# A change to a kernel

A Trainium2 kernel in Tile. Each change is traced through the code before it is run; then its result is given, and at the end why.

## The reference

~~~python
import math
import jax, jax.numpy as jnp
from jax import lax
import numpy as np
D_MODEL = 1024
BATCH = 1
SEQ = 1024
DEPTH = 1
HEAD_DIM = 64
MIX_WIDTH = D_MODEL
ATTN_WIDTH = MIX_WIDTH // 2
FOURIER_WIDTH = MIX_WIDTH - ATTN_WIDTH
N_FOURIER_GROUPS = FOURIER_WIDTH // HEAD_DIM
N_Q_HEADS = ATTN_WIDTH // HEAD_DIM
Q_PER_KV = 4
N_KV_HEADS = N_Q_HEADS // Q_PER_KV
KV_WIDTH = N_KV_HEADS * HEAD_DIM
IN_PROJ_WIDTH = FOURIER_WIDTH + ATTN_WIDTH + 2 * KV_WIDTH
WINDOW = 128
BLOCK = 128
N_BUCKETS = 32
MAX_DISTANCE = 128
N_EXPERTS = 16
CAPACITY_FACTOR = 2
D_EXPERT = 1024
N_ADA = 6
EPS = 1e-6
kernel_name = "hybrid_fourier_window_gqa_ec_moe_block"
def rmsnorm(x, g):
    xf = x.astype(jnp.float32)
    y = xf * lax.rsqrt(jnp.mean(xf * xf, axis=-1, keepdims=True) + EPS)
    return (y * g.astype(jnp.float32)).astype(x.dtype)
def t5_bucket(rel):
    half = N_BUCKETS // 2
    max_exact = half // 2
    ret = jnp.where(rel > 0, half, 0)
    n = jnp.abs(rel)
    nf = jnp.maximum(n, 1).astype(jnp.float32)
    large = max_exact + (jnp.log(nf / max_exact) / math.log(MAX_DISTANCE / max_exact)
                         * (half - max_exact)).astype(jnp.int32)
    large = jnp.minimum(large, half - 1)
    return ret + jnp.where(n < max_exact, n, large)
def fourier_mix(u, w_f, b_f):
    B, S, _ = u.shape
    ug = u.reshape(B, S, N_FOURIER_GROUPS, HEAD_DIM).astype(jnp.float32)
    mixed = jnp.fft.fft2(ug, axes=(1, 3), norm="ortho").real.astype(u.dtype)
    y = jnp.einsum('bsgc,gcd->bsgd', mixed, w_f) + b_f
    return y.reshape(B, S, FOURIER_WIDTH)
def windowed_gqa(q, k, v, rel_bias, sink):
    B, S = q.shape[:2]
    nb = S // BLOCK
    span = BLOCK + 2 * WINDOW
    pad = ((0, 0), (WINDOW, WINDOW), (0, 0), (0, 0))
    kp = jnp.pad(k, pad)
    vp = jnp.pad(v, pad)
    rel = jnp.arange(span)[None, :] - WINDOW - jnp.arange(BLOCK)[:, None]
    bias = rel_bias[t5_bucket(rel)].astype(jnp.float32)
    bias = bias.transpose(2, 0, 1).reshape(N_KV_HEADS, Q_PER_KV, BLOCK, span)
    band = jnp.abs(rel) <= WINDOW
    sink_l = sink.astype(jnp.float32).reshape(N_KV_HEADS, Q_PER_KV, 1, 1)
    scale = HEAD_DIM ** -0.5
    def one_block(i):
        start = i * BLOCK
        qb = lax.dynamic_slice_in_dim(q, start, BLOCK, axis=1)
        kb = lax.dynamic_slice_in_dim(kp, start, span, axis=1)
        vb = lax.dynamic_slice_in_dim(vp, start, span, axis=1)
        kpos = start - WINDOW + jnp.arange(span)
        valid = band & ((kpos >= 0) & (kpos < S))[None, :]
        logits = jnp.einsum('bqkrd,bjkd->bkrqj', qb, kb).astype(jnp.float32) * scale + bias
        logits = jnp.where(valid, logits, -jnp.inf)
        m = jnp.maximum(jnp.max(logits, axis=-1, keepdims=True), sink_l)
        p = jnp.exp(logits - m)
        denom = jnp.sum(p, axis=-1, keepdims=True) + jnp.exp(sink_l - m)
        return jnp.einsum('bkrqj,bjkd->bqkrd', (p / denom).astype(vb.dtype), vb)
    outs = lax.map(one_block, jnp.arange(nb))
    return outs.transpose(1, 0, 2, 3, 4, 5).reshape(B, S, ATTN_WIDTH)
def expert_choice_moe(h, w_router, w_gate, w_up, w_down):
    B, S, D = h.shape
    cap = CAPACITY_FACTOR * S // N_EXPERTS
    aff = jax.nn.softmax(jnp.einsum('bsd,de->bse', h, w_router).astype(jnp.float32), axis=-1)
    g, idx = lax.top_k(aff.transpose(0, 2, 1), cap)
    xin = jax.vmap(lambda hb, ib: hb[ib])(h, idx)
    a = jnp.einsum('becd,edf->becf', xin, w_gate)
    u = jnp.einsum('becd,edf->becf', xin, w_up)
    y = jnp.einsum('becf,efd->becd', jax.nn.silu(a) * u, w_down)
    y = y * g[..., None].astype(y.dtype)
    return jax.vmap(lambda yb, ib: jnp.zeros((S, D), yb.dtype)
                    .at[ib.reshape(-1)].add(yb.reshape(-1, D)))(y, idx)
def setup_inputs(seed: int = 0) -> dict:
    key = jax.random.key(seed)
    ks = jax.random.split(key, 18)
    f32 = jnp.float32
    nrm = lambda k, shape, s: jax.random.normal(k, shape, f32) * s
    L, D = DEPTH, D_MODEL
    return {
        "x": nrm(ks[0], (BATCH, SEQ, D), 1.0),
        "c": nrm(ks[1], (BATCH, D), 1.0),
        "rel_bias": nrm(ks[2], (N_BUCKETS, N_Q_HEADS), 0.5),
        "w_ada": nrm(ks[3], (L, D, N_ADA * D), 0.5 * D ** -0.5),
        "b_ada": nrm(ks[4], (L, N_ADA * D), 0.02),
        "norm_mix_g": 1.0 + nrm(ks[5], (L, D), 0.02),
        "norm_ffn_g": 1.0 + nrm(ks[6], (L, D), 0.02),
        "w_in": nrm(ks[7], (L, D, IN_PROJ_WIDTH), D ** -0.5),
        "w_fourier": nrm(ks[8], (L, N_FOURIER_GROUPS, HEAD_DIM, HEAD_DIM), HEAD_DIM ** -0.5),
        "b_fourier": nrm(ks[9], (L, N_FOURIER_GROUPS, HEAD_DIM), 0.02),
        "q_norm_g": 1.0 + nrm(ks[10], (L, HEAD_DIM), 0.02),
        "k_norm_g": 1.0 + nrm(ks[11], (L, HEAD_DIM), 0.02),
        "sink": nrm(ks[12], (L, N_Q_HEADS), 1.0),
        "w_out": nrm(ks[13], (L, MIX_WIDTH, D), MIX_WIDTH ** -0.5),
        "w_router": nrm(ks[14], (L, D, N_EXPERTS), D ** -0.5),
        "w_gate": nrm(ks[15], (L, N_EXPERTS, D, D_EXPERT), D ** -0.5),
        "w_up": nrm(ks[16], (L, N_EXPERTS, D, D_EXPERT), D ** -0.5),
        "w_down": nrm(ks[17], (L, N_EXPERTS, D_EXPERT, D), D_EXPERT ** -0.5),
    }
def reference(x, c, rel_bias, w_ada, b_ada, norm_mix_g, norm_ffn_g, w_in, w_fourier,
              b_fourier, q_norm_g, k_norm_g, sink, w_out, w_router, w_gate, w_up, w_down):
    B, S, _ = x.shape
    split_cols = [FOURIER_WIDTH, FOURIER_WIDTH + ATTN_WIDTH, FOURIER_WIDTH + ATTN_WIDTH + KV_WIDTH]
    c_act = jax.nn.silu(c)
    for l in range(DEPTH):
        mod = jnp.einsum('bd,de->be', c_act, w_ada[l]) + b_ada[l]
        sh1, sc1, g1, sh2, sc2, g2 = [m[:, None, :] for m in jnp.split(mod, N_ADA, axis=-1)]
        h = rmsnorm(x, norm_mix_g[l]) * (1.0 + sc1) + sh1
        proj = jnp.einsum('bsd,de->bse', h, w_in[l])
        u_f, q, k, v = jnp.split(proj, split_cols, axis=-1)
        q = rmsnorm(q.reshape(B, S, N_KV_HEADS, Q_PER_KV, HEAD_DIM), q_norm_g[l])
        k = rmsnorm(k.reshape(B, S, N_KV_HEADS, HEAD_DIM), k_norm_g[l])
        v = v.reshape(B, S, N_KV_HEADS, HEAD_DIM)
        y_f = fourier_mix(u_f, w_fourier[l], b_fourier[l])
        y_a = windowed_gqa(q, k, v, rel_bias, sink[l])
        mixed = jnp.einsum('bse,ed->bsd', jnp.concatenate([y_f, y_a], axis=-1), w_out[l])
        x = x + g1 * mixed
        h2 = rmsnorm(x, norm_ffn_g[l]) * (1.0 + sc2) + sh2
        x = x + g2 * expert_choice_moe(h2, w_router[l], w_gate[l], w_up[l], w_down[l])
    return x
_drawn_inputs = setup_inputs
def setup_inputs(seed=0):
    import zlib
    import numpy as np
    out = dict(_drawn_inputs(seed))
    spreads = {}
    factors = {'rel_bias': 4.848,
     'b_ada': 3.583,
     'norm_mix_g': 8.0,
     'norm_ffn_g': 8.0,
     'b_fourier': 8.0,
     'q_norm_g': 8.0,
     'k_norm_g': 8.0,
     'sink': 8.0}
    for name, (base, spread) in spreads.items():
        noise = np.random.default_rng([zlib.crc32(name.encode()), seed]).standard_normal(out[name].shape)
        drawn = base * np.exp(spread * noise) if base else spread * noise
        out[name] = __import__('jax').numpy.asarray(drawn.astype(out[name].dtype))
    for name, factor in factors.items():
        out[name] = (out[name] * factor).astype(out[name].dtype)
    return out
~~~

## The kernel

This version passes the check below. Parts that the changes do not touch are left out, as marked.

~~~python
import math
from contextlib import ExitStack
import numpy as np
import concourse.bass as bass
import concourse.tile as tile
from concourse import mybir
from concourse._compat import with_exitstack
F32 = mybir.dt.float32
F32R = mybir.dt.float32r
BF = mybir.dt.bfloat16
I32 = mybir.dt.int32
AF = mybir.ActivationFunctionType
OP = mybir.AluOpType
AX = mybir.AxisListType
D = 1024
S = 1024
NT = 8
KC = 8
HD = 64
NH = 8
NE = 16
CAP = 128
EPS = 1e-6
NEG = -1.0e30
RAW1, RAW2, RAW3 = 3, 3, 4
VR, SB, PB, WB = 4, 10, 2, 4
NSW, RATE0, RATE1, RATE2 = 4, 1.0, 1.2, 1.6
@with_exitstack
def block_kernel(ctx: ExitStack, tc: tile.TileContext, t_in, out, dbg=None):
    nc = tc.nc
    PE, ACT, DVE, POOL, SP = nc.tensor, nc.scalar, nc.vector, nc.gpsimd, nc.sync
    def dump(name, ap):
        if dbg and name in dbg:
            SP.dma_start(dbg[name], ap)
    x = t_in["x"][0]
# ... lines 36 to 39 left out
    def pool(name, bufs=1, space=None, **kw):
        if space is None:
            return tc.tile_pool(name=name, bufs=bufs, reuse_waits="tile", **kw)
        return tc.tile_pool(name=name, bufs=bufs, space=space, **kw)
# ... lines 44 to 47 left out
    def pt(name="pt"):
        return ps.tile([128, 512], F32, name=name, tag="pt", bufs=2)
    def banks(stack, name, **tags):
        p = stack.enter_context(pool(name, space=bass.MemoryType.PSUM))
        return [lambda t=t, n=n: p.tile([128, 512], F32, name=t, tag=t, bufs=n) for t, n in tags.items()]
    def mm3(o, lh, ll, rh, rl, start, stop):
        PE.matmul(o, lh, rh, start=start, stop=False)
        PE.matmul(o, ll, rh, start=False, stop=False)
        PE.matmul(o, lh, rl, start=False, stop=stop)
    def split(hi, lo, src, eng=None):
        ACT.activation(hi, src, AF.Copy)
        (eng or DVE).tensor_tensor(lo, src, hi.bitcast(F32), op=OP.subtract)
    def raw(shape):
        return raw1.tile(shape, F32, name="raw", tag="raw")
    ident = cst.tile([128, 128], F32, name="ident")
    c_t = cst.tile([128, 8], F32, name="c_t")
    c_act = cst.tile([128, 8], F32, name="c_act")
    cols = cst.tile([128, 4, 8], F32, name="cols")
    bshc, bscc, ng1c, bfc = (cols[:, i, :] for i in range(4))
    ones = cst.tile([128, 128], F32, name="ones")
    mhalf = cst.tile([128, 16], F32, name="mhalf")
    G1c = cst.tile([128, 8], F32, name="G1c")
    sh1c = cst.tile([128, 8], F32, name="sh1c")
    aff = cst.tile([128, NT, NE], F32, name="aff")
    SP.dma_start(c_t, t_in["c"].rearrange("b (p j) -> (b p) j", j=8))
    ACT.activation(c_act, c_t, AF.Silu)
    POOL.memset(ones, 1.0)
    POOL.memset(mhalf, -0.5)
    md = dram.tile([4, D], F32, name="md")
    ydf = dram.tile([NT, 128, 4, 128], F32, name="ydf")
    yda = [dram.tile([128, 4, 128], F32, name=f"yda{t}") for t in range(NT)]
    h2d = dram.tile([S, D], F32, name="h2d")
    def mac(acc, u, n, j0):
        for j in range(n):
            w = c_act[:, j0 + j:j0 + j + 1]
            if j0 + j == 0:
                DVE.tensor_scalar(acc, u[:, j, :], w, None, op0=OP.mult)
            else:
                DVE.scalar_tensor_tensor(acc, u[:, j, :], w, acc, op0=OP.mult, op1=OP.add)
    def drain(g):
        for _ in g:
            pass
    def ada_row(acc, br, part, cc):
        col = part * 1024 + cc * 512
        for jh in range(2):
            u = raw([128, 4, 512])
            SP.dma_start(u, w_ada_v[:, jh * 4:jh * 4 + 4, col:col + 512])
            mac(acc, u, 4, jh * 4)
            yield
        yield
        SP.dma_start(br, b_ada[:, col:col + 512])
        p = pt()
        PE.matmul(p[0:1], ones[:, 0:1], acc, start=True, stop=True)
        DVE.tensor_tensor(br, p[0:1], br, op=OP.add)
        SP.dma_start(md[part - 2:part - 1, cc * 512:cc * 512 + 512], br)
    w_ada_v = w_ada.rearrange("(p j) c -> p j c", j=8)
    w_in_v = w_in.rearrange("(k p) c -> p k c", p=128)
    def rms(pool_, src, name, tag, bufs):
        junk = pool_.tile([128, D], BF, name="junk", tag=tag, bufs=bufs)
        ss = pool_.tile([128, 1], F32, name=name + "s", bufs=3)
        ACT.activation(junk, src, AF.Square, accum_out=ss)
        DVE.tensor_scalar(ss, ss, 1.0 / D, EPS, op0=OP.mult, op1=OP.add)
        rs = pool_.tile([128, 1], F32, name=name + "r", bufs=3)
        POOL.tensor_tensor(rs, ss, mhalf[:, 0:1], op=OP.pow)
        return rs
    p_at, p_u, p_a, p_f, p_b, p_c = (ExitStack() for _ in range(6))
    at = p_at.enter_context(pool("at", side="right"))
    ust = p_u.enter_context(pool("ust", side="right"))
    pa, = banks(p_a, "psA", pa=6)
    p1 = p_a.enter_context(pool("p1"))
    khi = at.tile([128, 2, S], F32R, name="khi")
    klo = at.tile([128, 2, S], F32R, name="klo")
    vf = at.tile([128, NT, 128], F32, name="vf")
    qn = [at.tile([128, 512], F32, name=f"qn{t}") for t in range(NT)]
    gg = at.tile([128, 64], F32, name="gg")
    u_n = [ust.tile([128, 512], F32, name=f"un{t}") for t in range(4)]
    u_hi = ust.tile([128, 4, 512], F32, name="u_hi")
    u_n += [u_hi[:, t, :] for t in range(4)]
    w_h, w_l = [], []
    xs = {}
    def stage():
        return p1.tile([128, 1280], F32, name="ws", bufs=2)
    def load_x(t):
        xs[t] = p1.tile([128, D], F32, name="xt", bufs=4)
        SP.dma_start(xs[t], x[t * 128:(t + 1) * 128, :])
    def norm_x(t):
        rs = rms(p1, xs[t], "x", tag="hf", bufs=2)
        ACT.activation(xs[t], xs[t], AF.Copy, scale=rs)
    def load_mod(kc):
        u = raw([128, 8, 2, 128])
        for i, part in enumerate((1, 0)):
            SP.dma_start(u[:, :, i, :], w_ada_v[:, :, part * 1024 + kc * 128:part * 1024 + kc * 128 + 128])
        return u.rearrange("p j a c -> p j (a c)")
    def mod_mac(kc):
        acc = p1.tile([128, 256], F32, name="macc", bufs=2)
        mac(acc, mods.pop(kc), 8, 0)
        return acc
    def mod_cols(kc, acc, work):
        mp = pt()
        for i in range(2):
            PE.matmul(mp[:, 2 * i:2 * i + 2], acc[:, i * 128:i * 128 + 128], ones[:, 0:2], start=True, stop=True)
        work()
        DVE.scalar_tensor_tensor(G1c[:, kc:kc + 1], mp[:, 0:1], bscc[:, kc:kc + 1], ng1c[:, kc:kc + 1],
                                 op0=OP.add, op1=OP.mult)
        DVE.tensor_tensor(sh1c[:, kc:kc + 1], mp[:, 2:3], bshc[:, kc:kc + 1], op=OP.add)
    def chunk(i, kc0, nk):
        tp = pt()
        n = 2 * nk * 128
        for a in range(nk):
            for s_ in range(2):
                PE.transpose(tp[:, (2 * a + s_) * 128:(2 * a + s_ + 1) * 128],
                             xs[2 * i + s_][:, (kc0 + a) * 128:(kc0 + a + 1) * 128], ident)
        hf = p1.tile([128, 512], F32, name="hf", bufs=2)
        hi = p1.tile([128, 4, 128], F32R, name="hh", bufs=3)
        lo = p1.tile([128, 4, 128], F32R, name="hl", bufs=3)
        for a in range(nk):
            kc = kc0 + a
            ACT.activation(hf[:, a * 256:a * 256 + 256], tp[:, a * 256:a * 256 + 256], AF.Identity,
                           scale=G1c[:, kc:kc + 1], bias=sh1c[:, kc:kc + 1])
        split(hi[:, :2 * nk, :].rearrange("p a b -> p (a b)"), lo[:, :2 * nk, :].rearrange("p a b -> p (a b)"),
              hf[:, :n], POOL)
        return hi, lo
    def qknorm(t, kk):
        q_n = qn[t]
        ACT.activation(sq[:, 512:], kk, AF.Square)
        ACT.activation(sq[:, :512], q_n, AF.Square)
        qs = ust.tile([128, 10], F32, name="qs", bufs=2)
        DVE.tensor_reduce(qs, sq.rearrange("p (h d) -> p h d", d=64), axis=AX.X, op=OP.add)
        DVE.tensor_scalar(qs, qs, 1.0 / HD, EPS, op0=OP.mult, op1=OP.add)
        qr = ust.tile([128, 10], F32, name="qr", bufs=2)
        POOL.tensor_tensor(qr, qs, mhalf[:, :10], op=OP.pow)
        yield
        qv = q_n.rearrange("p (h d) -> p h d", d=64)
        DVE.tensor_tensor(qv, qv, qr[:, :8, None].to_broadcast([128, 8, 64]), op=OP.mult)
        kv_ = kk.rearrange("p (h d) -> p h d", d=64)
        DVE.tensor_tensor(kv_, kv_, qr[:, 8:10, None].to_broadcast([128, 2, 64]), op=OP.mult)
        kd = ust.tile([128, 2, 2, 64], F32, name="kd", bufs=2)
        for dup in range(2):
            DVE.tensor_tensor(kd[:, :, dup, :], kv_, gg[:, None, :].to_broadcast([128, 2, 64]), op=OP.mult)
        yield
        p = pt()
        for kv in range(2):
            PE.transpose(p[:, kv * 128:kv * 128 + 128], kd[:, kv].rearrange("p a d -> p (a d)"), ident)
        split(khi[:, :, t * 128:t * 128 + 128], klo[:, :, t * 128:t * 128 + 128],
              p[:, :256].rearrange("p (a b) -> p a b", b=128))
    mods = {0: load_mod(0)}
    stage()
    for n_ in ("hf", "hh", "hl"):
        p1.tile([128, 4, 128], F32 if n_ == "hf" else F32R, name=n_, bufs=2 if n_ == "hf" else 3)
    load_x(0)
    load_x(1)
    rows = p1.tile([32, 128], F32, name="rows")
    SP.dma_start(ident, t_in["k_ident"])
    SP.dma_start(rows[0:16], b_ada[:, 0:2048].rearrange("l (j p) -> (l j) p", p=128))
    SP.dma_start(rows[16:24], t_in["norm_mix_g"].rearrange("l (j p) -> (l j) p", p=128))
    SP.dma_start(rows[24:28], t_in["b_fourier"].rearrange("l (j a) d -> (l j) (a d)", a=2))
    p = pt()
    PE.transpose(p[:, :28], rows[:28], ident[:28, :28])
    DVE.tensor_copy(cols.rearrange("p a b -> p (a b)")[:, :28], p[:, :28])
    DVE.tensor_scalar(bscc, bscc, 1.0, None, op0=OP.add)
    norm_x(0)
    norm_x(1)
    def prep(i, kc, nk):
        if i:
            return chunk(i, kc, nk)
        r = stage()
        SP.dma_start(r, w_in_v[:, kc, :])
        if kc + 2 < 8:
            mods[kc + 2] = load_mod(kc + 2)
        def work():
            ACT.activation(w_h[kc], r, AF.Copy)
            for eng, c0, c1 in ((POOL, 0, 768), (DVE, 768, 1280)):
                eng.tensor_tensor(w_l[kc][:, c0:c1], r[:, c0:c1], w_h[kc][:, c0:c1].bitcast(F32), op=OP.subtract)
        mod_cols(kc, maccs.pop(kc), work)
        c = chunk(i, kc, nk)
        if kc + 1 < 8:
            maccs[kc + 1] = mod_mac(kc + 1)
        return c
    bg, ada = [], []
    def bg_tick(m):
        for g in bg:
            next(g, None)
        if ada:
            next(ada[0], None)
    def ada_all():
        for part in (2, 4, 3, 5):
            for cc in range(2):
                yield from ada_row(racc, br[0:1], part, cc)
    seq = [(0, kc, 1) for kc in range(8)] + [(i, kc, 2) for i in range(1, 4) for kc in (0, 2, 4, 6)]
    mods[1] = load_mod(1)
    maccs = {0: mod_mac(0)}
    w_h = [p1.tile([128, 1280], F32R, name=f"wh{k}") for k in range(8)]
    w_l = [p1.tile([128, 1280], F32R, name=f"wl{k}") for k in range(8)]
    hs_ = prep(*seq[0])
    accs = None
    for m, (i, kc0, nk) in enumerate(seq):
        if m + 1 < len(seq):
            i2, k2, _ = seq[m + 1]
            nxt = prep(*seq[m + 1])
            if i2 < 3 and k2 == (0 if i2 else 6):
                load_x(2 * i2 + 2)
                load_x(2 * i2 + 3)
            if i2 < 3 and k2 == (6 if i2 else 7):
                norm_x(2 * i2 + 2)
                norm_x(2 * i2 + 3)
        if kc0 == 0:
            accs = [[pa(), pa(), pa()] for _ in range(2)]
        if m == 7:
            ws = [stage(), stage()]
            sq, racc = ws[0][:, :640], ws[0][:, 640:1152]
            br = ws[1][:, :512]
        if m == 8:
            rb = p1.tile([32, 8], F32, name="rb")
            SP.dma_start(rb, t_in["rel_bias"])
            oh, brow = racc[0:32], br[0:8]
            SP.dma_start(oh, t_in["k_bucket"])
            SP.dma_start(brow, t_in["k_band"].to_broadcast([8, 512]))
            p = pt()
            PE.matmul(p[:8], rb, oh, start=True, stop=True)
            DVE.tensor_tensor(brow, p[:8], brow, op=OP.add)
            bd = dram.tile([8, 512], F32, name="bd")
            SP.dma_start(bd, brow)
            bd2 = dram.tile([128, 8, 512], F32, name="bd2")
            SP.dma_start(bd2, bd[None, :, :].to_broadcast([128, 8, 512]))
            ada.append(ada_all())
            qg, kg = (p1.tile([128, 64], F32, name=n_) for n_ in ("qg", "kg"))
            SP.dma_start(qg, t_in["q_norm_g"].to_broadcast([128, 64]))
            SP.dma_start(kg, t_in["k_norm_g"].to_broadcast([128, 64]))
            DVE.scalar_tensor_tensor(gg, qg, HD ** -0.5, kg, op0=OP.mult, op1=OP.mult)
        for a in range(nk):
            kc = kc0 + a
            for s_ in range(2):
                lh, ll = hs_[0][:, 2 * a + s_, :], hs_[1][:, 2 * a + s_, :]
                for acc, c0, c1 in zip(accs[s_], (0, 512, 1024), (512, 1024, 1280)):
                    mm3(acc[:, :c1 - c0], lh, ll, w_h[kc][:, c0:c1], w_l[kc][:, c0:c1], kc == 0, kc == 7)
                if kc < 7:
                    bg_tick(2 * kc + s_)
                else:
                    t = 2 * i + s_
                    au, aq, ak = accs[s_]
                    kk = ust.tile([128, 128], F32, name="kk", bufs=2)
                    ACT.activation(u_n[t], au, AF.Copy)
                    DVE.tensor_copy(qn[t], aq)
                    ACT.activation(kk, ak[:, :128], AF.Copy)
                    ACT.activation(vf[:, t, :], ak[:, 128:256], AF.Copy)
                    bg.append(qknorm(t, kk))
        hs_ = nxt
    for g in ada:
        drain(g)
    dfts = [raw([128, 4, 512])]
    r = raw([128, 768])
    dfts += [r[:, 0:512].rearrange("p (j c) -> p j c", j=2), r[:, None, 512:640], r[:, None, 640:768]]
    for i, r in enumerate(dfts):
        SP.dma_start(r, t_in[f"k_dft{i}"].rearrange("(j p) c -> p j c", p=128))
    for g in bg[:-2]:
        drain(g)
    for g in bg[-2:]:
        next(g)
    p_a.close()
    pb = p_b.enter_context(pool("pb"))
    pf = p_f.enter_context(pool("pf", side="right"))
    bias = pb.tile([128, 8, 384], F32, name="bias")
    SP.dma_start(bias, bass.AP(tensor=bd2.tensor, offset=bd2.offset + 127,
                               ap=[[8 * 512 - 1, 128], [512, 8], [1, 384]]))
    sink = pb.tile([128, NH], F32, name="sink")
    SP.dma_start(sink, t_in["sink"].to_broadcast([128, NH]))
    zero = pb.tile([128, 3, 64], F32, name="zero")
    POOL.memset(zero, 0.0)
    vring = [(pb.tile([128, 320], F32R, name=f"vh{i}"), pb.tile([128, 320], F32R, name=f"vl{i}")) for i in range(VR)]
    for hl_ in vring:
        for o in hl_:
            POOL.tensor_copy(bass.AP(tensor=o.tensor, offset=o.offset, ap=[list(o.ap[0]), [128, 3], [1, 64]]), zero)
    vs = [vring[t % VR] for t in range(NT)]
    def hilo(slot, r):
        h = pf.tile([128, 512], F32R, name=f"f{slot}h")
        l = pf.tile([128, 512], F32R, name=f"f{slot}l")
        split(h, l, r)
        return h, l
    def fold(slot, a, b):
        r = pf.tile([128, 512], F32, name="fd", bufs=2)
        DVE.tensor_tensor(r, a, b, op=OP.subtract)
        POOL.tensor_tensor(a, a, b, op=OP.add)
        return hilo(slot, r)
    pj, lgb, ypb = banks(p_b, "psB", pj=2, lg=3, yp=1)
    def vprep(t):
        h, l = vs[t]
        hv, lv = (o[:, 64:320].rearrange("p (a b) -> p a b", b=128)[:, :, 0:64] for o in (h, l))
        split(hv, lv, vf[:, t, :].rearrange("p (a b) -> p a b", b=64))
    st = {}
    def fourier():
        dh, dl, p1 = [], [], []
        for i, (rows, wid) in enumerate(((512, 512), (256, 256), (128, 128), (128, 128))):
            n = rows // 128
            r = dfts[i]
            h = pf.tile([128, n, wid], F32R, name=f"dh{i}")
            l = pf.tile([128, n, wid], F32R, name=f"dl{i}")
            dh.append(h)
            dl.append(l)
            for j in range(n):
                split(h[:, j], l[:, j], r[:, j])
                if i == 0:
                    st[0, j] = fold(j, u_n[j], u_n[j + 4])
                    yield
        for half in range(2):
            b1s = [pj(), pj()]
            for j in range(4):
                h, l = st[0, j]
                for k in range(2):
                    cc = 2 * half + k
                    mm3(b1s[k], h[:, cc * 128:cc * 128 + 128], l[:, cc * 128:cc * 128 + 128], dh[0][:, j, :],
                        dl[0][:, j, :], j == 0, j == 3)
                yield
            for x in ("h", "l"):
                p1.append(pf.tile([128, 2, 512], F32R, name=f"p1{x}{half}", tag=f"d{x}0" if half else f"p1{x}"))
            for k in range(2):
                split(p1[-2][:, k], p1[-1][:, k], b1s[k])
                yield
        cs = pf.tile([128, 2, 128], F32, name="cs")
        SP.dma_start(cs, t_in["k_cs"].rearrange("a p c -> p a c"))
        wf = pf.tile([128, 4, 128], F32, name="wf")
        POOL.memset(wf, 0.0)
        for g in range(8):
            o = (g % 2) * 64
            SP.dma_start(wf[o:o + 64, g // 2, o:o + 64], t_in["w_fourier"][0, g])
        Af = pf.tile([128, 4, 128], F32, name="Af")
        ABh = pf.tile([128, 2, 4, 128], F32R, name="ABh")
        ABl = pf.tile([128, 2, 4, 128], F32R, name="ABl")
        p512 = pf.tile([128, 4, 2], F32, name="p512")
        zero2 = pf.tile([128, 2], F32, name="zero2")
        POOL.memset(zero2, 0.0)
        for j in range(2):
            st[1, j] = fold(j, u_n[j], u_n[j + 2])
        yield
        st[2, 0] = fold(2, u_n[0], u_n[1])
        st[3, 0] = hilo(3, u_n[0])
        yield
        for i in range(2):
            p = pj()
            for cc in range(4):
                PE.matmul(p[:, cc * 128:cc * 128 + 128], cs[:, i, :], wf[:, cc, :], start=True, stop=True)
            p = p.rearrange("p (a b) -> p a b", b=128)
            if i == 0:
                DVE.tensor_copy(Af, p)
            split(ABh[:, i], ABl[:, i], p)
            yield
        for cc in range(4):
            b2 = pj()
# ... lines 395 to 400 left out
            ph_ = pf.tile([128, 2, 256], F32R, name="p2h", bufs=1)
            pl_ = pf.tile([128, 2, 256], F32R, name="p2l", bufs=1)
# ... lines 403 to 434 left out
    def span(t):
        return [b for b in (t - 1, t, t + 1) if 0 <= b < NT]
    def qprep(t, kv):
        pq = pt()
        for hp in range(2):
            PE.transpose(pq[:, hp * 128:hp * 128 + 128], qn[t][:, (kv * 2 + hp) * 128:(kv * 2 + hp + 1) * 128], ident)
        qk = pb.tile([128, 2, 2, 128], F32R, name="qk", bufs=2)
        pqv = pq[:, :256].rearrange("p (a b) -> p a b", b=128)
        for par in range(2):
            hi_r = slice(par * 64, par * 64 + 64)
            lo_r = slice(64 - par * 64, 128 - par * 64)
            ACT.activation(qk[hi_r, :, par, :], pqv[hi_r], AF.Copy)
            DVE.tensor_tensor(qk[lo_r, :, par, :], pqv[hi_r], qk[hi_r, :, par, :].bitcast(F32), op=OP.subtract)
        qks[t, kv] = qk
    def front(t, kv):
# ... lines 450 to 454 left out
        m = pb.tile([128, 4], F32, name="m", bufs=4)
        negm = pb.tile([128, 4], F32, name="negm", bufs=4)
        den = pb.tile([128, 4], F32, name="den", bufs=4)
        es = pb.tile([128, 4], F32, name="es", bufs=4)
        rin = pb.tile([128, 4], F32, name="rin", bufs=4)
        sk = sink[:, kv * 4:kv * 4 + 4]
        sbs = []
        for i in range(4):
# ... lines 463 to 465 left out
            sb = pb.tile([128, 384], F32, name="sb", bufs=SB)
# ... lines 467 to 472 left out
        DVE.tensor_tensor(es, sk, m, op=OP.subtract)
# ... lines 474 to 478 left out
        DVE.tensor_tensor(den, den, es, op=OP.add)
# ... lines 480 to 484 left out
    def back(t, kv):
# ... lines 486 to 488 left out
        def flip_p(bi):
            pp = pt()
            for s_, i in enumerate((0, 2, 1, 3)):
                PE.transpose(pp[:, s_ * 128:s_ * 128 + 128], sbs[i][:, bi * 128:bi * 128 + 128], ident)
            ph_ = pb.tile([128, 512], F32R, name="pth", bufs=PB)
            pl_ = pb.tile([128, 512], F32R, name="ptl", bufs=PB)
            split(ph_, pl_, pp)
            return ph_, pl_
# ... lines 497 to 509 left out
        if po is None:
            ya = pb.tile([128, 2, 128], F32, name="ya", bufs=2)
# ... lines 512 to 518 left out
    def ysplit(t, kv):
        h = p3.tile([128, 2, 128], F32R, name="yah", bufs=3)
        l = p3.tile([128, 2, 128], F32R, name="yal", bufs=3)
        return h, l
    def load_x2(t):
        xh = raw([128, 2, D])
        SP.dma_start(xh[:, 0], x[t * 128:(t + 1) * 128, :])
        yt = at.tile([128, 4, 128], F32, name="yt", tag="qn0")
        SP.dma_start(yt, ydf[t])
        yh = p3.tile([128, 4, 128], F32R, name="yh", bufs=2)
        yl = p3.tile([128, 4, 128], F32R, name="yl", bufs=2)
        split(yh, yl, yt)
        xts[t] = xh, yh, yl
    def oproj(t):
# ... lines 533 to 538 left out
        for kv in range(2):
            hl_ = ydone[t, kv]
            if hl_ is None:
                ya = p3.tile([128, 2, 128], F32, name="yb", bufs=1)
                SP.dma_start(ya, yda[t][:, kv * 2:kv * 2 + 2, :])
                hl_ = ysplit(t, kv)
                split(hl_[0], hl_[1], ya)
            lhs += [(hl_[0][:, k, :], hl_[1][:, k, :]) for k in range(2)]
        bk = pj if t < NT - 2 else lgb
        for hf in range(2):
            cs_ = slice(hf * 512, hf * 512 + 512)
            o = bk()
            for kc in range(8):
                mm3(o, lhs[kc][0], lhs[kc][1], wo_h[kc // 2][:, kc % 2, cs_], wo_l[kc // 2][:, kc % 2, cs_],
                    kc == 0, kc == 7)
                if hf and kc == 2 and t + 1 < NT:
                    load_x2(t + 1)
                yield
            DVE.tensor_tensor(x2[:, cs_], o, x2[:, cs_], op=OP.add)
            if hf == 0 and t >= 1:
                yield from tail(t - 1)
        SP.dma_start(out2[rows, :], x2)
        rs = rms(at, x2, "o", "qn1", 1)
        DVE.scalar_tensor_tensor(h2, x2, rs, G2_r, op0=OP.mult, op1=OP.mult)
        POOL.tensor_tensor(h2, h2, sh2_r, op=OP.add)
        SP.dma_start(h2d[rows, :], h2)
        h2s[t] = h2
    def tail(t):
        h2 = h2s.pop(t)
        h2T = p3.tile([128, 8, 128], F32, name="h2T", bufs=1)
        for b in range(2):
            p = pt()
            for k in range(4):
                PE.transpose(p[:, k * 128:k * 128 + 128], h2[:, (4 * b + k) * 128:(4 * b + k + 1) * 128], ident)
            ACT.activation(h2T[:, 4 * b:4 * b + 4].rearrange("p a b -> p (a b)"), p, AF.Copy)
            yield
        pl_ = pt()
        for kc in range(8):
            PE.matmul(pl_[:16, :128], wr[:, kc, :], h2T[:, kc, :], start=(kc == 0), stop=(kc == 7))
            if kc % 4 == 3:
                yield
        lgT = p3.tile([16, 128], F32, name="lgT", bufs=2)
        ACT.activation(lgT, pl_[:16, :128], AF.Copy)
        pq = pt()
        PE.transpose(pq[:, :16], lgT, ident[:16, :16])
        mx = p3.tile([128, 1], F32, name="mx", bufs=2)
        DVE.tensor_reduce(mx, pq[:, :16], axis=AX.X, op=OP.max, negate=True)
        sm = p3.tile([128, 1], F32, name="sm", bufs=2)
        ex = p3.tile([128, 16], F32, name="ex", bufs=2)
        ACT.activation(ex, pq[:, :16], AF.Exp, bias=mx, accum_out=sm)
        rsm = p3.tile([128, 1], F32, name="rsm", bufs=2)
        DVE.reciprocal(rsm, sm)
        DVE.tensor_scalar(aff[:, t, :], ex, rsm, None, op0=OP.mult)
    def wo_split():
        for k in range(4):
            for j in range(2):
                r = wo_raw[k][:, j]
                if k == 3:
                    DVE.tensor_tensor(r, r, g1_r, op=OP.mult)
                split(wo_h[k][:, j], wo_l[k][:, j], r, POOL if k == 1 else DVE)
                yield
            if k == 0:
                wo_raw.append(raw([128, 2, D]))
                SP.dma_start(wo_raw[3], wo_v[:, 6:8, :])
        load_x2(0)
        ng2 = raw([128, D])
        SP.dma_start(ng2, t_in["norm_ffn_g"].to_broadcast([128, D]))
        DVE.scalar_tensor_tensor(G2_r, G2_r, 1.0, ng2, op0=OP.add, op1=OP.mult)
        yield from filler2()
    def filler2():
        rate[0] = RATE2
        for t in range(NT):
            yield from oproj(t)
        yield from tail(NT - 1)
    debt, rate = [0.0], [RATE1]
    def tick():
        debt[0] += rate[0]
        while debt[0] >= 1.0:
            debt[0] -= 1.0
            next(fill[0], None)
    ydone, h2s, xts = {}, {}, {}
    fr, qks = {}, {}
    po, p3 = None, None
    units = [(t, kv) for t in range(NT) for kv in range(2)]
    fill = [fourier()]
    vprep(0)
    vprep(1)
    qprep(*units[0])
    lateq = bg[-2:]
    for n in range(len(units) + 2):
        if n == 1:
            wo_v = w_out.rearrange("(k p) c -> p k c", p=128)
# ... lines 631 to 633 left out
            g1_r = [pf.tile([128, 512], F32, name=f"g1_{h}") for h in range(2)]
            for h in range(2):
                SP.dma_start(g1_r[h], md[0:1, h * 512:h * 512 + 512].to_broadcast([128, 512]))
        if n == NSW:
            drain(fill[0])
# ... lines 639 to 643 left out
            g1_r = p3.tile([128, D], F32, name="g1_r", tag="h2T", bufs=1)
            SP.dma_start(g1_r, md[0:1, :].to_broadcast([128, D]))
            sh2_r, G2_r = (p3.tile([128, D], F32, name=n_) for n_ in ("sh2_r", "G2_r"))
            wr = p3.tile([128, 8, NE], F32, name="wr")
            for i, r in enumerate((sh2_r, G2_r)):
                SP.dma_start(r, md[i + 1:i + 2, :].to_broadcast([128, D]))
            for k in range(4):
                wo_h.append(po.tile([128, 2, D], F32R, name=f"woh{k}"))
                wo_l.append(po.tile([128, 2, D], F32R, name=f"wol{k}"))
            fill, rate = [wo_split()], [RATE0]
            SP.dma_start(wr, t_in["w_router"][0].rearrange("(k p) e -> p k e", p=128))
        fg = front(*units[n]) if n < len(units) else iter(())
        bg = back(*units[n - 2]) if n >= 2 else iter(())
        next(fg, None)
        next(bg, None)
        next(fg, None)
        next(bg, None)
        next(bg, None)
        drain(fg)
        for g in lateq:
            next(g, None)
        if n + 1 < len(units):
            qprep(*units[n + 1])
            tick()
        drain(bg)
        if NSW - 3 <= n < NSW:
            k = n - NSW + 3
            for h in range(2):
                v = wo_raw[k][:, :, h * 512:h * 512 + 512]
                POOL.tensor_tensor(v, v, g1_r[h][:, None, :].to_broadcast([128, 2, 512]), op=OP.mult)
        if n % 2 and n // 2 + 2 < NT:
            vprep(n // 2 + 2)
    drain(fill[0])
# ... lines 677 to 681 left out
    rt = ctx.enter_context(pool("rt"))
    pa, = banks(ctx, "psM", pa=6)
    g2_r = rt.tile([128, D], F32, name="g2_r")
    SP.dma_start(g2_r, md[3:4, :].to_broadcast([128, D]))
    tri = rt.tile([128, 128], BF, name="tri")
    tri_f = rt.tile([128, 2, 128], F32, name="tri_f")
# ... lines 688 to 690 left out
    ones_b = rt.tile([128, 128], BF, name="ones_b")
    POOL.memset(ones_b, 1.0)
    affT = rt.tile([128, 128], F32, name="affT")
    p = pt()
    PE.transpose(p[:, :128], aff.rearrange("p t e -> p (t e)"), ident)
    ACT.activation(affT, p[:, :128], AF.Copy)
    srt = rt.tile([128, 128], F32, name="srt")
# ... lines 698 to 701 left out
    def bitonic(a, n, name):
        cur = a
        for st_ in (64, 32, 16, 8, 4, 2, 1):
            nx = rt.tile([n, 128], F32, name=name, tag=name, bufs=2)
            cv = cur.rearrange("p (g two s) -> p g two s", two=2, s=st_)
            nv = nx.rearrange("p (g two s) -> p g two s", two=2, s=st_)
            DVE.tensor_tensor(nv[:, :, 0, :], cv[:, :, 0, :], cv[:, :, 1, :], op=OP.max)
            DVE.tensor_tensor(nv[:, :, 1, :], cv[:, :, 0, :], cv[:, :, 1, :], op=OP.min)
            cur = nx
        return cur
    def merge(a, n, name):
        b = rt.tile([n, 128], F32, name=name + "b")
        DVE.tensor_copy(b, a[n:2 * n, ::-1])
        r = rt.tile([n, 128], F32, name=name + "m")
        DVE.tensor_tensor(r, a[:n, :], b, op=OP.max)
        return r
    s2 = bitonic(merge(srt, 64, "m1"), 64, "b1")
    s3 = bitonic(merge(s2, 32, "m2"), 32, "b2")
    p = pt()
    PE.matmul(p[:16, :128], ident[0:32, 16:32], s3, start=True, stop=True)
    mfin = rt.tile([16, 128], F32, name="mfin")
    DVE.tensor_tensor(mfin, s3[:16, :], p[:16, 127::-1], op=OP.max)
    thr = rt.tile([16, 1], F32, name="thr")
    DVE.tensor_reduce(thr, mfin, axis=AX.X, op=OP.min)
    dg = rt.tile([16, 16], F32, name="dg")
# ... lines 727 to 729 left out
    thb = rt.tile([128, NE], F32, name="thb")
    DVE.tensor_copy(thb, p[:, :16])
    ge = rt.tile([128, 16, NE], BF, name="ge")
# ... lines 733 to 736 left out
    for i, sh in enumerate((1, 2, 4, 8)):
        nx = rt.tile([128, 16, NE], BF, name=f"cum{i}")
# ... lines 739 to 744 left out
    pos1 = rt.tile([128, 16, NE], F32, name="pos1")
    DVE.scalar_tensor_tensor(pos1.rearrange("p a e -> p (a e)"), p[:, :256], 1.0, ge.rearrange("p a e -> p (a e)"),
                             op0=OP.add, op1=OP.mult)
    pos = rt.tile([128, NT, NE], F32, name="pos")
    DVE.tensor_tensor(pos, pos1[:, 0:8, :], pos1[:, 8:16, :], op=OP.add)
    dump("pos", pos)
    aux = rt.tile([128, NT, NE, 6], BF, name="aux")
    SP_aux = rt.tile([128, NT, 2], F32, name="auxf")
    SP.dma_start(SP_aux, t_in["k_tok"])
    DVE.tensor_copy(aux[:, :, :, 0:2], SP_aux[:, :, None, :].to_broadcast([128, NT, NE, 2]))
    r1 = rt.tile([128, NT, NE], F32, name="r1")
# ... lines 756 to 764 left out
    def unit(src, u):
        n_unit[0] += 1
        i = n_unit[0] % (RAW1 + RAW2 + RAW3)
        rp = raw1 if i < RAW1 else raw3 if i < RAW1 + RAW3 else raw2
        r = rp.tile([128, 2, D], F32, name="raw", tag="raw")
        SP.dma_start(r, src.rearrange("(k p) c -> p k c", p=128)[:, 2 * u:2 * u + 2, :])
        h = wk.tile([128, 2, D], F32R, name="wh", bufs=WB)
        l = wk.tile([128, 2, D], F32R, name="wl", bufs=WB)
        split(h, l, r)
        return h, l
    def product(acc, xh, xl, src, u):
        wh, wl = unit(src, u)
        for k in range(2):
            kc = 2 * u + k
            for hf in range(2):
                cs_ = slice(hf * 512, hf * 512 + 512)
                mm3(acc[hf], xh[:, kc, :], xl[:, kc, :], wh[:, k, cs_], wl[:, k, cs_], kc == 0, kc == 7)
    def gather(e):
        oneh = wk.tile([128, NT, 128], BF, name="oneh", bufs=1)
# ... lines 784 to 788 left out
        ax = wk.tile([128, 6], F32, name="ax", bufs=2)
        DVE.tensor_copy(ax, p[:, :6])
        idx = wk.tile([128, 1], I32, name="idx", bufs=4)
        DVE.tensor_tensor(idx, ax[:, 0:1], ax[:, 1:2], op=OP.add)
        gt = wk.tile([128, 2], F32, name="gt", bufs=4)
        DVE.tensor_tensor(gt[:, 0:1], ax[:, 3:4], ax[:, 4:5], op=OP.add)
        DVE.tensor_tensor(gt[:, 1:2], gt[:, 0:1], ax[:, 2:3], op=OP.add)
        xe = wk.tile([128, D], F32, name="xe", bufs=2)
        POOL.indirect_dma_start(out=xe, out_offset=None, in_=h2d,
                                in_offset=bass.IndirectOffsetOnAxis(ap=idx[:, :1], axis=0))
        return idx, gt[:, 1:2], xe
    def flip(src, name, bufs):
        h = wk.tile([128, 8, 128], F32R, name=name + "h", bufs=bufs)
        l = wk.tile([128, 8, 128], F32R, name=name + "l", bufs=bufs)
        for b in range(2):
            p = pt()
            for k in range(4):
                PE.transpose(p[:, k * 128:k * 128 + 128], src[:, (4 * b + k) * 128:(4 * b + k + 1) * 128], ident)
            split(h[:, 4 * b:4 * b + 4], l[:, 4 * b:4 * b + 4], p.rearrange("p (a b) -> p a b", b=128))
        return h, l
    def put(e, hT):
        o = [pa(), pa()]
        for u in range(4):
            product(o, hT[0], hT[1], w_down[e], u)
        idx, gate, _ = gs[e]
        ys = wk.tile([128, D], F32, name="ys", bufs=1)
        for hf in range(2):
            cs_ = slice(hf * 512, hf * 512 + 512)
            DVE.scalar_tensor_tensor(ys[:, cs_], o[hf], gate, g2_r[:, cs_], op0=OP.mult, op1=OP.mult)
        POOL.indirect_dma_start(out=out2, out_offset=bass.IndirectOffsetOnAxis(ap=idx[:, :1], axis=0),
                                in_=ys, in_offset=None, compute_op=OP.add)
# ... lines 820 to 822 left out
    for e in range(NE + 1):
# ... lines 824 to 835 left out
        hs = wk.tile([128, D], F32, name="hs", bufs=1)
        for hf in range(2):
# ... lines 838 to 843 left out
        for hf in range(2):
# ... lines 845 to 847 left out
def _bucket(rel):
    n = np.abs(rel)
    nf = np.maximum(n, 1).astype(np.float32)
    large = 8 + (np.log(nf / np.float32(8)) / np.float32(math.log(16.0)) * np.float32(8)).astype(np.int32)
    large = np.minimum(large, 15)
    return np.where(rel > 0, 16, 0) + np.where(n < 8, n, large)
# ... lines 854 to 856 left out
    def dft(rows, ks):
        ang = (s[:rows, None] * np.asarray(ks)[None, :]) % 1024 * (2 * np.pi / 1024)
        return np.concatenate([np.cos(ang), np.sin(ang)], axis=1)
# ... lines 860 to 885 left out
_INS = ["x", "c", "rel_bias", "w_ada", "b_ada", "norm_mix_g", "norm_ffn_g", "w_in", "w_fourier", "b_fourier",
        "q_norm_g", "k_norm_g", "sink", "w_out", "w_router", "w_gate", "w_up", "w_down"]
def kernel(**inputs):
# ... lines 889 to 892 left out
    for name, a in [(n, inputs[n]) for n in _INS] + list(constants().items()):
        a = np.ascontiguousarray(a)
        arrays[f"in_{name}_dram"] = a
        t_in[name] = nc.dram_tensor(f"in_{name}_dram", a.shape, mybir.dt.from_np(a.dtype), kind="ExternalInput").ap()
    out = nc.dram_tensor("out_0_dram", (1, S, D), F32, kind="ExternalOutput").ap()
# ... lines 898 to 902 left out
~~~

## The check

Each version is built for the chip and then run in the instruction-level simulator with its race detector on. The run must end, and the outputs must be finite and agree with the reference within bounds. A version can fail by a data race, a semaphore race, a deadlock, NaN or inf, wrong values, a read of memory that it has not written, or a refusal by the build. The simulator fills memory that was never written with NaN and refuses most reads of bytes that still belong to an earlier tile. Tile gives a tile its slot at its first write; tiles of one tag take their slots in the order in which the code first writes them, while other ready work may be reordered; a deadlock over slots is found when the kernel is built.

## Change 1, to the kernel above

~~~diff
--- before.py
+++ after.py
@@ -87,16 +87,16 @@
     def drain(g):
         for _ in g:
             pass
-    def ada_row(acc, br, part, cc):
+    def ada_row(acc, br, px, part, cc):
         col = part * 1024 + cc * 512
         for jh in range(2):
             u = raw([128, 4, 512])
             SP.dma_start(u, w_ada_v[:, jh * 4:jh * 4 + 4, col:col + 512])
-            mac(acc, u, 4, jh * 4)
-            yield
-        yield
+            for j in (0, 2):
+                mac(acc, u[:, j:j + 2], 2, jh * 4 + j)
+                yield
         SP.dma_start(br, b_ada[:, col:col + 512])
-        p = pt()
+        p = px()
         PE.matmul(p[0:1], ones[:, 0:1], acc, start=True, stop=True)
         DVE.tensor_tensor(br, p[0:1], br, op=OP.add)
         SP.dma_start(md[part - 2:part - 1, cc * 512:cc * 512 + 512], br)
@@ -113,7 +113,7 @@
     p_at, p_u, p_a, p_f, p_b, p_c = (ExitStack() for _ in range(6))
     at = p_at.enter_context(pool("at", side="right"))
     ust = p_u.enter_context(pool("ust", side="right"))
-    pa, = banks(p_a, "psA", pa=6)
+    pu, pv, px = banks(p_a, "psA", pu=4, pv=1, px=1)
     p1 = p_a.enter_context(pool("p1"))
     khi = at.tile([128, 2, S], F32R, name="khi")
     klo = at.tile([128, 2, S], F32R, name="klo")
@@ -150,23 +150,24 @@
         DVE.scalar_tensor_tensor(G1c[:, kc:kc + 1], mp[:, 0:1], bscc[:, kc:kc + 1], ng1c[:, kc:kc + 1],
                                  op0=OP.add, op1=OP.mult)
         DVE.tensor_tensor(sh1c[:, kc:kc + 1], mp[:, 2:3], bshc[:, kc:kc + 1], op=OP.add)
-    def chunk(i, kc0, nk):
+    def chunk(ts, kc0, nk):
         tp = pt()
-        n = 2 * nk * 128
+        w = len(ts) * 128
+        n = nk * w
         for a in range(nk):
-            for s_ in range(2):
-                PE.transpose(tp[:, (2 * a + s_) * 128:(2 * a + s_ + 1) * 128],
-                             xs[2 * i + s_][:, (kc0 + a) * 128:(kc0 + a + 1) * 128], ident)
+            for s_, t in enumerate(ts):
+                PE.transpose(tp[:, a * w + s_ * 128:a * w + s_ * 128 + 128],
+                             xs[t][:, (kc0 + a) * 128:(kc0 + a + 1) * 128], ident)
         hf = p1.tile([128, 512], F32, name="hf", bufs=2)
-        hi = p1.tile([128, 4, 128], F32R, name="hh", bufs=3)
-        lo = p1.tile([128, 4, 128], F32R, name="hl", bufs=3)
+        hi = p1.tile([128, 512], F32R, name="hh", bufs=3)
+        lo = p1.tile([128, 512], F32R, name="hl", bufs=3)
         for a in range(nk):
             kc = kc0 + a
-            ACT.activation(hf[:, a * 256:a * 256 + 256], tp[:, a * 256:a * 256 + 256], AF.Identity,
-                           scale=G1c[:, kc:kc + 1], bias=sh1c[:, kc:kc + 1])
-        split(hi[:, :2 * nk, :].rearrange("p a b -> p (a b)"), lo[:, :2 * nk, :].rearrange("p a b -> p (a b)"),
-              hf[:, :n], POOL)
+            ACT.activation(hf[:, a * w:a * w + w], tp[:, a * w:a * w + w], AF.Identity, scale=G1c[:, kc:kc + 1],
+                           bias=sh1c[:, kc:kc + 1])
+        split(hi[:, :n], lo[:, :n], hf[:, :n], POOL)
         return hi, lo
+    px_ = [px]
     def qknorm(t, kk):
         q_n = qn[t]
         ACT.activation(sq[:, 512:], kk, AF.Square)
@@ -178,14 +179,14 @@
         POOL.tensor_tensor(qr, qs, mhalf[:, :10], op=OP.pow)
         yield
         qv = q_n.rearrange("p (h d) -> p h d", d=64)
-        DVE.tensor_tensor(qv, qv, qr[:, :8, None].to_broadcast([128, 8, 64]), op=OP.mult)
+        POOL.tensor_tensor(qv, qv, qr[:, :8, None].to_broadcast([128, 8, 64]), op=OP.mult)
         kv_ = kk.rearrange("p (h d) -> p h d", d=64)
-        DVE.tensor_tensor(kv_, kv_, qr[:, 8:10, None].to_broadcast([128, 2, 64]), op=OP.mult)
+        POOL.tensor_tensor(kv_, kv_, qr[:, 8:10, None].to_broadcast([128, 2, 64]), op=OP.mult)
         kd = ust.tile([128, 2, 2, 64], F32, name="kd", bufs=2)
         for dup in range(2):
-            DVE.tensor_tensor(kd[:, :, dup, :], kv_, gg[:, None, :].to_broadcast([128, 2, 64]), op=OP.mult)
+            POOL.tensor_tensor(kd[:, :, dup, :], kv_, gg[:, None, :].to_broadcast([128, 2, 64]), op=OP.mult)
         yield
-        p = pt()
+        p = px_[0]()
         for kv in range(2):
             PE.transpose(p[:, kv * 128:kv * 128 + 128], kd[:, kv].rearrange("p a d -> p (a d)"), ident)
         split(khi[:, :, t * 128:t * 128 + 128], klo[:, :, t * 128:t * 128 + 128],
@@ -193,7 +194,7 @@
     mods = {0: load_mod(0)}
     stage()
     for n_ in ("hf", "hh", "hl"):
-        p1.tile([128, 4, 128], F32 if n_ == "hf" else F32R, name=n_, bufs=2 if n_ == "hf" else 3)
+        p1.tile([128, 512], F32 if n_ == "hf" else F32R, name=n_, bufs=2 if n_ == "hf" else 3)
     load_x(0)
     load_x(1)
     rows = p1.tile([32, 128], F32, name="rows")
@@ -207,9 +208,9 @@
     DVE.tensor_scalar(bscc, bscc, 1.0, None, op0=OP.add)
     norm_x(0)
     norm_x(1)
-    def prep(i, kc, nk):
-        if i:
-            return chunk(i, kc, nk)
+    def prep(ts, kc, nk):
+        if nk > 1:
+            return chunk(ts, kc, nk)
         r = stage()
         SP.dma_start(r, w_in_v[:, kc, :])
         if kc + 2 < 8:
@@ -219,12 +220,12 @@
             for eng, c0, c1 in ((POOL, 0, 768), (DVE, 768, 1280)):
                 eng.tensor_tensor(w_l[kc][:, c0:c1], r[:, c0:c1], w_h[kc][:, c0:c1].bitcast(F32), op=OP.subtract)
         mod_cols(kc, maccs.pop(kc), work)
-        c = chunk(i, kc, nk)
+        c = chunk(ts, kc, nk)
         if kc + 1 < 8:
             maccs[kc + 1] = mod_mac(kc + 1)
         return c
     bg, ada = [], []
-    def bg_tick(m):
+    def bg_tick():
         for g in bg:
             next(g, None)
         if ada:
@@ -232,26 +233,29 @@
     def ada_all():
         for part in (2, 4, 3, 5):
             for cc in range(2):
-                yield from ada_row(racc, br[0:1], part, cc)
-    seq = [(0, kc, 1) for kc in range(8)] + [(i, kc, 2) for i in range(1, 4) for kc in (0, 2, 4, 6)]
+                yield from ada_row(racc, br[0:1], px, part, cc)
+    seq = [((0, 1), kc, 1) for kc in range(8)] + [((t,), kc, 4) for t in range(2, NT) for kc in (0, 4)]
     mods[1] = load_mod(1)
     maccs = {0: mod_mac(0)}
     w_h = [p1.tile([128, 1280], F32R, name=f"wh{k}") for k in range(8)]
     w_l = [p1.tile([128, 1280], F32R, name=f"wl{k}") for k in range(8)]
     hs_ = prep(*seq[0])
     accs = None
-    for m, (i, kc0, nk) in enumerate(seq):
+    for m, (ts, kc0, nk) in enumerate(seq):
         if m + 1 < len(seq):
-            i2, k2, _ = seq[m + 1]
             nxt = prep(*seq[m + 1])
-            if i2 < 3 and k2 == (0 if i2 else 6):
-                load_x(2 * i2 + 2)
-                load_x(2 * i2 + 3)
-            if i2 < 3 and k2 == (6 if i2 else 7):
-                norm_x(2 * i2 + 2)
-                norm_x(2 * i2 + 3)
+        if m == 5:
+            load_x(2)
+            load_x(3)
+        if m == 6:
+            norm_x(2)
+        if m >= 8 and kc0 == 0:
+            if ts[0] + 2 < NT:
+                load_x(ts[0] + 2)
+            if ts[0] + 1 < NT:
+                norm_x(ts[0] + 1)
         if kc0 == 0:
-            accs = [[pa(), pa(), pa()] for _ in range(2)]
+            accs = [[pu(), pu(), (pv, px)[s_]()] for s_ in range(len(ts))]
         if m == 7:
             ws = [stage(), stage()]
             sq, racc = ws[0][:, :640], ws[0][:, 640:1152]
@@ -276,14 +280,14 @@
             DVE.scalar_tensor_tensor(gg, qg, HD ** -0.5, kg, op0=OP.mult, op1=OP.mult)
         for a in range(nk):
             kc = kc0 + a
-            for s_ in range(2):
-                lh, ll = hs_[0][:, 2 * a + s_, :], hs_[1][:, 2 * a + s_, :]
+            for s_, t in enumerate(ts):
+                o = (a * len(ts) + s_) * 128
+                lh, ll = (h[:, o:o + 128] for h in hs_)
                 for acc, c0, c1 in zip(accs[s_], (0, 512, 1024), (512, 1024, 1280)):
                     mm3(acc[:, :c1 - c0], lh, ll, w_h[kc][:, c0:c1], w_l[kc][:, c0:c1], kc == 0, kc == 7)
-                if kc < 7:
-                    bg_tick(2 * kc + s_)
-                else:
-                    t = 2 * i + s_
+                if m >= 8:
+                    bg_tick()
+                if kc == 7:
                     au, aq, ak = accs[s_]
                     kk = ust.tile([128, 128], F32, name="kk", bufs=2)
                     ACT.activation(u_n[t], au, AF.Copy)
@@ -299,11 +303,12 @@
     dfts += [r[:, 0:512].rearrange("p (j c) -> p j c", j=2), r[:, None, 512:640], r[:, None, 640:768]]
     for i, r in enumerate(dfts):
         SP.dma_start(r, t_in[f"k_dft{i}"].rearrange("(j p) c -> p j c", p=128))
-    for g in bg[:-2]:
+    for g in bg[:-1]:
         drain(g)
-    for g in bg[-2:]:
+    for g in bg[-1:]:
         next(g)
     p_a.close()
+    px_[0] = pt
     pb = p_b.enter_context(pool("pb"))
     pf = p_f.enter_context(pool("pf", side="right"))
     bias = pb.tile([128, 8, 384], F32, name="bias")
@@ -624,7 +629,7 @@
     vprep(0)
     vprep(1)
     qprep(*units[0])
-    lateq = bg[-2:]
+    lateq = bg[-1:]
     for n in range(len(units) + 2):
         if n == 1:
             wo_v = w_out.rearrange("(k p) c -> p k c", p=128)
~~~

### Trace

1. Hunks in the diff's order.
- `ada_row`: takes `px`; each half row now makes two `mac` calls of 2 slices, with a yield after each; its PSUM tile moves from tag "pt" to "px".
- Banks: `pa=6` becomes `pu=4, pv=1, px=1`.
- `chunk`: takes a tuple `ts`, uses width `w`, and makes `hi`/`lo` flat [128, 512]. `px_ = [px]` is new.
- `qknorm`: four multiplies move from DVE to POOL, and the PSUM tile comes from `px_[0]()`.
- The tiles that reserve hf/hh/hl take the new shape.
- `prep`: branches on `nk > 1`.
- `seq`: 8 steps for tiles (0,1), then 12 steps with one tile and four K chunks each. New `load_x`/`norm_x` moments, new accumulator choice, ticks only from m = 8.
- Tail: all generators but the last are drained, the last is stepped once, `px_[0] = pt` after the close, `lateq = bg[-1:]`.

2. Banks. The "pt" tag holds 2, and psA holds 4+1+1 = 6, for 8 in all. That equals the 8 banks per partition that the Trainium skill's PSUM page gives. psB later opens with 2+3+1 = 6 after `p_a.close()`, as before.

3. Accumulators at m = 0. `[[pu(), pu(), (pv, px)[s_]()] for s_ in range(len(ts))]` gives tile 0 pu, pu, pv and tile 1 pu, pu, px. They are held over m = 0..7. Does any other user of px come between? `bg_tick()` runs only under `if m >= 8`, `bg` is empty until kc 7 at m = 7, and `ada` is appended at m = 8. The next px tile is therefore first written after tile 1's copies out of `ak` have been written in the code. No later px tile is needed by m = 0..7, so no cycle forms.

4. m = 8, ts = (2,): pu, pu, pv. These need the slots of tile 0, whose readers `ACT.activation(u_n[t], au...)`, `DVE.tensor_copy(qn[t], aq)` and the kk and vf copies stand at m = 7. m = 10 takes the other two pu slots and pv again; pv waits for the kk and vf copies of tile 2 at the end of m = 9. Those copies depend only on earlier work: the matmuls and, for the slot of `kk`, g0's POOL steps on tile 0's `kk`. The single pv slot costs a stall, not a cycle.

5. px from m = 8 on. Tick 1 runs step 1 of g0 and g1, tick 2 their POOL step, tick 3 their PSUM step. In tick 3 g0 takes px, transposes and splits; then g1 takes px and waits for g0's split. ada takes px on its fifth tick, with the matmul and the DVE add inside one step. Can a px tile stay open over a yield? In both generators the tile's last reader comes before the next yield or the end, so each is released before the next one in the code.

6. `mac(acc, u[:, j:j + 2], 2, jh * 4 + j)`. For jh = 0, j = 0, weight 0 takes the `j0 + j == 0` branch and overwrites; then weight 1. j = 2 gives weights 2 and 3. jh = 1 gives 4..7 with u slices 0..3. Each slice meets its own weight, in the old summation order. There are 4 yields per row and 8 rows, so 32. Ticks: 12 steps of 4 chunks, 48. The rows end inside the loop and `for g in ada: drain(g)` finds nothing left. At a row's end the matmul reads `acc`, and the next row's first `mac` overwrites it in the same tick; that is a write-after-read on one tile, which the framework orders.

7. `chunk` indices. (0,1) with nk = 1: w = 256, n = 256, transposes at 0 and 128, one activation over 0:256. The reader's `o = (a * len(ts) + s_) * 128` is 0 or 128. (2,) with nk = 4: w = 128, n = 512, transposes at 0, 128, 256, 384, activations of 128 columns each with `G1c[:, kc]` for kc 0..3 and later 4..7; o = a*128. For the last step, (7,) at kc0 = 4, the same offsets hold. tp is filled to 512 fp32, exactly one bank. No column of `hi` or `lo` is read beyond n.

8. start/stop. For one tile, kc runs 0..3 at even m and 4..7 at odd m, with `kc == 0` once and `kc == 7` once, and `accs` is renewed only at kc0 == 0. Each accumulator has its own bank, so one start flag does not clear another group's bits.

9. Is each `xs[t]` loaded and normalized before its transposes? Tiles 2 and 3 are loaded at m = 5, and `norm_x(2)` runs at m = 6; `prep(seq[8])` runs at m = 7. m = 8: `load_x(4)`, `norm_x(3)`; `prep` for tile 3 is at m = 9. m = 10: load 5, norm 4; the prep for 4 is at m = 11. m = 14, tile 5: load 7, norm 6. m = 16: norm 7, and its prep follows at m = 17. Each tile is normalized exactly once. Slots, with 4 of xt: tile 4 takes tile 0's, whose last transpose stood in prep at m = 6. Tile 6 at m = 12 takes tile 2's, last read by prep at m = 8. No deadlock.

10. The hf tag is shared with `junk`, bf16 [128, 1024] = 2048 bytes, the same as 512 fp32. hh and hl keep 2048 bytes per slot, 3 slots, with two chunks live. Space is unchanged.

11. POOL operands: `qv`, `kv_`, `qr`, `kd` and `gg` are fp32 in SBUF, so the ban on GPSIMD in PSUM is not touched. `kk` and `qn` are SBUF copies of the accumulators. Is `gg` written before the POOL read? The DVE write is issued at m = 8 before the first tick, and the read comes in tick 2. The framework tracks the edges on these tiles, those between two POOL steps as well as the cross-engine ones.

12. Working tiles of qknorm: `sq` lies in ws[0], columns 0:640, racc in 640:1152, disjoint. kk has two slots: tiles 0 and 1 at m = 7, tile 2 at the end of m = 9, when g0 and g1 ended by tick 3. qs, qr and kd have two slots each and at most two generators run together.

13. Tail. g6 is appended at m = 17 and gets 8 ticks, finishing. g7 is appended at m = 19 after that step's tick, so `next(g)` runs exactly its first step, the one that reads `sq` from p1. Then p_a closes. Does g7 call a closed px? Its second step comes at n = 0, in ust; its third at n = 1 evaluates `px_[0]()` after `px_[0] = pt`. That line closes it. Block 7 of khi/klo is needed only from t = 6, n = 12. The closing of ust is in left-out lines, but g7 ends at n = 1, as the two late generators did before.

14. Names: `pa` is rebound at psM before its later printed users. `ts` and `t` at the outer level are not read later unset. Parts of `front`, `back`, `fourier` and `oproj` are left out; nothing is assumed of them.

15. Weighing. No fault has been found. The riskiest access is g7's late PSUM tile after psA is closed, closed by `px_[0] = pt`; next comes px's double role as accumulator and scratch, closed by `if m >= 8`. The forecast is that the check is passed.

Verdict before the run: it passes the check (chance of passing: 90 in 100).

### Result

The version passed the check.

## Why change 1 passed

A near version gave wrong values:

~~~text
output 0 (1, 1024, 1024): relative error 7.104e-02 (under 2e-2 is asked for); farthest at (0, 376, 27): 46.94724655151367 for -43.91363525390625
~~~

From that version to this one:

~~~diff
--- before.py
+++ after.py
@@ -245,8 +245,8 @@
         if m + 1 < len(seq):
             nxt = prep(*seq[m + 1])
-        if m == 6:
+        if m == 5:
             load_x(2)
             load_x(3)
-        if m == 7:
+        if m == 6:
             norm_x(2)
         if m >= 8 and kc0 == 0:
~~~

The easiest place to break was the order of tile 2's in-place scaling against its first transposes. At m = 7 `nxt = prep(*seq[m + 1])` builds `seq[8]`, which is `((2,), 0, 4)`, so `chunk` transposes the first four 128-column chunks of `xs[2]`. The call stands at the top of the body. `norm_x(2)` under `if m == 6:` therefore comes a whole trip earlier, and `load_x(2)` at m = 5 earlier still.

The near version put `norm_x(2)` at m = 7, after that `prep`. The transposes then read raw x for kc 0..3, while kc 4..7, prepared at m = 8, were scaled. The framework keeps program order between conflicting accesses to one tile, here the transposes' reads and the in-place scaling, so no race arises, only finite wrong values. The message's farthest row, 376, lies in tile 2 (rows 256 to 383), as this predicts. The rule comes from the code: `xs[t]` is scaled in place, so its normalization must stand before its first `chunk`.

The other tiles keep this order: `norm_x(ts[0] + 1)` runs at the even m, and the next tile's first `prep` at the odd m that follows. The late generator's closed bank tag is avoided by `px_[0] = pt`.

On a chip. No chip run of this version is shown, and a pass in the simulator leaves that open.

The trace in hindsight. The forecast was right. Step 9 decided it: it puts `norm_x(2)` at m = 6 and `prep(seq[8])` at m = 7, and its later pairs (norm 3 at m = 8 with prep at m = 9, norm 7 at m = 16 with prep at m = 17) recount correctly. The 32 yields against 48 ticks, the 8 ticks of g6 and the 8 banks also hold. Step 15 ranked the px accesses as riskiest, although the near version's fault sat in step 9's order. Step 13 left the closing of `ust` to left-out lines; the pass settles that doubt for the simulator, as it does the deadlock questions about px and pv.

To carry over. When a software-pipelined loop is renumbered and prepares step m + 1 at the top of trip m, check for each tile that its load and in-place scaling stand before the `prep` that first reads it, above all at the seam between two schedules.
